# A change to a kernel

A Trainium2 kernel in raw Bass. Each change is traced through the code before it is run; then its result is given, and at the end why.

## The inputs

From the reference program:

~~~python
D_MODEL = 1024
BATCH = 1
SEQ = 256
DEPTH = 1
GROUP_HEADS = 4
HEAD_DIM = 64
GROUP_WIDTH = GROUP_HEADS * HEAD_DIM
N_GROUPS = 4
D_MIX = N_GROUPS * GROUP_WIDTH
IN_SIZES = (GROUP_WIDTH, GROUP_WIDTH, GROUP_WIDTH, GROUP_WIDTH, GROUP_HEADS, GROUP_HEADS, GROUP_WIDTH, GROUP_WIDTH, GROUP_WIDTH, GROUP_WIDTH, GROUP_WIDTH, GROUP_WIDTH, GROUP_WIDTH, GROUP_WIDTH, GROUP_WIDTH, GROUP_WIDTH)
N_IN = sum(IN_SIZES)
MLSTM_F_OFFSET = 4 * GROUP_WIDTH + GROUP_HEADS
MLSTM_CHUNK = 64
HGRN_CHUNK = 64
SCONV_WIDTH = 3
MOBA_BLOCK = 256
MOBA_TOPK = 3
MOBA_QCHUNK = 32
REL_BUCKETS = 32
REL_MAX_DIST = 128
N_MEM = 256
CROSS_HEADS = 4
CROSS_HEAD_DIM = 128
CROSS_WIDTH = CROSS_HEADS * CROSS_HEAD_DIM
D_FF = 2816
FFN_CONV_WIDTH = 3
RMS_EPS = 1e-6
NEG_BIG = -1e30
FOX_HEADS = 8
NSA_HEADS = 8
NSA_GROUPS = 2
NSA_HPG = NSA_HEADS // NSA_GROUPS
BRANCH_WIDTH = 512
N_BRANCH = 2
N_NSA_BRANCH = 3
ROPE_DIM = HEAD_DIM // 4
ROPE_THETA = 500000.0
Q_BLOCK = 128
CMP_LEN = 32
def setup_inputs(seed=0):
    out = dict(first_inputs(seed))
    for name, value in second_inputs(seed + 1).items():
        if name != "x":
            out[name + "_2"] = value
    return out
def setup_inputs(seed=0):
    import zlib
    import numpy as np
    out = dict(_drawn_inputs(seed))
    spreads = {}
    factors = {'mlstm_norm': 3.443,
     'hgrn_norm': 3.324,
     'ffn_conv_b': 8.0,
     'norm_mix_2': 8.0,
     'fox_f_bias_2': 64.0,
     'nsa_cmp_pos_2': 8.0,
     'norm_ffn_2': 8.0,
     'peer_u_2': 2.932,
     'norm_final_2': 8.122}
    for name, (base, spread) in spreads.items():
        noise = np.random.default_rng([zlib.crc32(name.encode()), seed]).standard_normal(out[name].shape)
        drawn = base * np.exp(spread * noise) if base else spread * noise
        out[name] = jnp.asarray(drawn.astype(out[name].dtype))
    for name, factor in factors.items():
        out[name] = (out[name] * factor).astype(out[name].dtype)
    return out
~~~

## The kernel

This version passes the check below. Parts that the changes do not touch are left out, as marked.

~~~python
from contextlib import ExitStack
import numpy as np
import concourse.bass as bass
from concourse import mybir
P = 128
T = 256
NT = T // P
DM = 1024
KC = DM // P
PC = 1024
NR = 4
NB = 4
HD = 64
# ... lines 14 to 28 left out
GW = 256
# ... lines 30 to 107 left out
def jobs():
    out = []
    n = {}
    def job(name, sem):
        n[sem] = n.get(sem, 0) + 1
        out.append((name, sem, n[sem]))
# ... lines 114 to 225 left out
JOBS = jobs()
JOB = {name: n for n, (name, _, _) in enumerate(JOBS)}
def build(nc, a):
    with ExitStack() as ctx:
        sems = {}
        def S(name):
            if name not in sems:
                sems[name] = ctx.enter_context(nc.semaphore(name))
            return sems[name]
        BASE = -(-nc.sbuf_base // 32) * 32
        def sb(name, at, n, dt=F32):
# ... lines 237 to 241 left out
        at = 176 + wide
# ... lines 243 to 245 left out
        halves = sb("halves", at + NR * PC, 2 * NR * PC, F32R).rearrange("p (s r n) -> p s r n", s=2, r=NR)
        hi, lo = halves[:, 0], halves[:, 1]
# ... lines 248 to 257 left out
        ring = ctx.enter_context(nc.psum_tensor("ring", [P, NB, 512], F32))[:]
        acc = ctx.enter_context(nc.psum_tensor("acc", [P, NT, 2, 512], F32))[:]
        accf = acc.rearrange("p t n c -> p t (n c)")
# ... lines 261 to 278 left out
        x = pl.take(NT * DM).rearrange("p (t d) -> p t d", t=NT)
        const = pl.take(NCONST - 256)
        xn = pl.take(NT * DM).rearrange("p (t d) -> p t d", t=NT)
        tmp = pl.take(DM)
        gain = pl.take(DM)
        att = pl.take(3 * 1024)
        attS, attP, attT = (att[:, k * 1024:(k + 1) * 1024].rearrange("p (b n) -> p b n", b=2) for k in range(3))
        squared = att[:, 0:DM]
        root_rows = tmp[:, 0:T].rearrange("p (t n) -> p t n", t=NT)
        root_T = tmp[:, T:2 * T]
# ... lines 289 to 299 left out
        r1 = pl.take(4 * NT * GW).rearrange("p (k t n) -> p k t n", k=4, t=NT)
        RR = {"hi": r1[:, 0], "av": r1[:, 1], "mo": r1[:, 2], "hg": r1[:, 3]}
        rows1 = pl.take(7 * GW)
# ... lines 303 to 307 left out
        ya = pl.take(NT * GW).rearrange("p (t n) -> p t n", t=NT)
# ... lines 309 to 311 left out
        hmo = pl.take(2 * NT * GW)
        hm, ho = (hmo[:, k * NT * GW:(k + 1) * NT * GW].rearrange("p (t n) -> p t n", t=NT) for k in range(2))
# ... lines 314 to 318 left out
        memr = area[:, pl.at - NT * DM:pl.at].rearrange("p (t d) -> p t d", t=NT)
        pad = pl.take(2 * 258).rearrange("p (k t) -> p k t", k=2)
        oc = hgD
        relv = gain[:, 0:512]
# ... lines 323 to 351 left out
        mg = pl.take(NT * 2 * DM).rearrange("p (t b n) -> p t b n", t=NT, b=2)
# ... lines 353 to 367 left out
        turned_routes = acc[:, 0, 1, 0:3 * P].rearrange("p (k t) -> p k t", k=3)
# ... lines 369 to 379 left out
        xkeep = nc.dram_tensor("xkeep", [P, NT * DM], F32).ap()
        ahead = nc.dram_tensor("ahead", [AHEAD, P, T], F32).ap()
        ss, rms_x, rms, rstd = small[:, 0:4], small[:, 4:6], small[:, 6:8], small[:, 8:10]
# ... lines 383 to 400 left out
            def link(ins, name=chain):
                counts[name] = counts.get(name, 0) + 1
                ins.then_inc(S(name), 1)
                eng.wait_ge(S(name), counts[name])
# ... lines 405 to 408 left out
        def _(sp):
            sp.dma_start(x[:, 0, :], a["x"][0, 0:P]).then_inc(S("ld_x0"), 16)
            sp.dma_start(fixc, a["consts"][:, 0:256]).then_inc(S("ld_const"), 16)
            def load(q, b):
                sp.dma_start(raw[:, b, :], a["wstream"][q]).then_inc(S(f"raw{b}"), 16)
# ... lines 414 to 419 stand in the diff
                    for b in range(NR):
                        sp.wait_ge(S("lo_ready"), NR * i + b + 1)
                        load(NR * i + NR + b, b)
            for q in range(NR + max(rounds, 0) * NR, npiece):
                sp.wait_ge(S("lo_ready"), q - NR + 1)
                load(q, q % NR)
            sp.wait_ge(S("ex_coef"), AHEAD + 2)
            sp.dma_start(x.rearrange("p t d -> p (t d)"), xkeep).then_inc(S("x_back"), 16)
# ... lines 428 to 434 stand in the diff
        def _(pe):
            mm = nc.tensor.matmul
            def bank(name):
                n = JOB[name]
                if n >= NB:
                    _, sem, value = JOBS[n - NB]
                    pe.wait_ge(S(sem), value)
# ... lines 442 to 462 left out
            def norm_T(k):
                banks = [(acc[:, j // 2, j % 2, :] if k else bank(("xn", k, j))).rearrange("p (i t) -> p i t", i=2)
                         for j in range(4)]
                for t in range(NT):
                    for c in range(KC):
                        if c % 4 == 0:
                            pe.wait_ge(S("xn_ready"), 2 * (NT * k + t) + 1 + c // 4)
                        ins = nc.tensor.transpose(banks[c // 2][:, c % 2, t * P:(t + 1) * P], xn[:, t, c * P:(c + 1) * P],
                                                  ident)
                        if t and c % 2:
                            if k:
# ... lines 474 to 481 stand in the diff
                        c = 4 * h + i
                        ins = nc.tensor.transpose(b[:, i * P:(i + 1) * P], x[:, t, c * P:(c + 1) * P], ident)
                    done(ins, ("xn", k, t, h))
            def proj_unscaled(key, k, X=X2):
                banks = [acc[:, 0, j, 0:T] for j in range(2)]
                pe.wait_ge(S("xnh_ready"), 8 + 2 * (k - 1))
# ... lines 488 to 493 stand in the diff
                        ins = mm(banks[j], wh, X[0][:, c, :], start=c == 0, stop=False)
                        if c == 0 and j == 0 and q > 0:
                            ins.then_inc(S("piece_free"), 1)
                        mm(banks[j], wl, X[0][:, c, :], start=False, stop=False)
# ... lines 498 to 507 left out
            def root_row(k):
                pe.wait_ge(S("root_rows"), k - 2)
                pe.wait_ge(S("acc_free"), NT * ((0, 0, 0, 2, 3, 6)[k]))
                for t in range(NT):
                    ins = nc.tensor.transpose(acc[:, 1, 0, t * P:(t + 1) * P], root_rows[:, t, :], ident)
                ins.then_inc(S("root_turned"), 1)
            def proj_fresh(name, key, k):
                b = (bank(name) if k else acc[:, 0, 0, :]).rearrange("p (k t) -> p k t", k=2)
# ... lines 516 to 547 left out
            def proj_R(name, key):
                b = bank(name).rearrange("p (t n) -> p t n", t=2)
                (q0, r0), (q1, r1_) = piece(key, 0), piece(key, 1)
                for t in range(NT):
                    tok = slice(t * P, (t + 1) * P)
# ... lines 553 to 559 left out
            def proj_acc(use, keys, src, need=None, hooks={}):
                pieces = [(key, k) for key in keys for k in range(2)]
                last = len(pieces) - 1
                def products(c, q, r, t, free):
                    for n in range(2):
                        tok = slice(t * P, (t + 1) * P)
                        ins = mm3(acc[:, t, n, :], (src[0][:, c, tok], src[1][:, c, tok]),
# ... lines 567 to 572 left out
                for group in groups:
                    held = {}
                    for t in range(NT):
                        for c in group:
# ... lines 577 to 580 left out
                            if c == 0 and use > 1:
                                pe.wait_ge(S("acc_free"), NT * (use - 2) + t + 1)
# ... lines 583 to 585 left out
            def wide(out, key, k, done=None, free=None, tiles=range(NT)):
                q, r = piece((key[0], key[1] + k // 2), k % 2)
                for t in tiles:
                    tok = slice(t * P, (t + 1) * P)
# ... lines 590 to 595 left out
            def merge_quarter(j, k, tiles=range(NT), free=None):
                if k == 0 and j >= 2:
                    pe.wait_ge(S("merge_gated"), j - 1)
                wide(lambda t: acc[:, t, j % 2, :], ("merge", 2 * j), k,
# ... lines 600 to 605 left out
            def rows_to_T(name, src, c0, n=2):
                b = bank(name).rearrange("p (c t) -> p c t", c=2)
                for ci in range(n):
                    for t in range(NT):
                        ins = nc.tensor.transpose(b[:, ci, t * P:(t + 1) * P],
                                                  src[:, t, (c0 + ci) * P:(c0 + ci + 1) * P], ident)
                done(ins, name)
            def tile_to_T(name, src, t):
                b = bank(name)
                for c in range(4):
                    ins = nc.tensor.transpose(b[:, c * P:(c + 1) * P], src[:, t, c * P:(c + 1) * P], ident)
                done(ins, name)
            def score(u):
# ... lines 619 to 623 left out
                tok = slice(t * P, (t + 1) * P)
# ... lines 625 to 674 left out
            def attention(units, u0):
                steps = len(units) + (2 if units is ATT1 else 0)
                for i in range(steps):
                    if i < len(units):
                        score(u0 + i)
                    if units is ATT1 and i < len(MEM):
# ... lines 681 to 684 left out
                        else:
                            for k in range(2 * i - 4, 2 * i - 2):
                                wide(lambda t: acc[:, t, 0, :], ("cv", 0), k, lambda ins, t: ins.then_inc(S("cv_done"), 1))
# ... lines 688 to 732 left out
            def level(lv):
                pe.wait_ge(S("hg_x"), lv + 1)
                for t in range(NT):
                    b = bank(("hG", lv, t))
                    for h in EVEN_ODD[4]:
                        if h == 1:
                            fence(ins)
                        r = slice((h % 2) * HD, (h % 2) * HD + HD)
# ... lines 741 to 747 left out
            ML = [(0, [0, 1], slice(0, T)), (0, [2, 3], slice(0, T)), (1, [0, 1, 2, 3], slice(P, T))]
# ... lines 749 to 780 left out
            for h in EVEN_ODD[4]:
                if h == 1:
                    fence(ins)
                r = slice((h % 2) * HD, (h % 2) * HD + HD)
# ... lines 785 to 828 left out
            def mixed(t, c):
                if t == 0 and c % 2 == 0:
                    if c == 2:
                        pe.wait_ge(S("conv_split"), 1)
                    else:
# ... lines 834 to 840 stand in the diff
                score(len(ATT1))
            proj_T(("cq", 1), ("cq", 1), X2, first_scores)
            cross_attention(len(ATT1))
            def cross_out_T():
                pe.wait_ge(S("att_out"), len(ATT1) + len(ATT2))
                tile_to_T(("coT", 1), oc, 1)
            def crossed(t, c):
                if c == 0:
# ... lines 849 to 855 stand in the diff
            for f in range(2, FC):
                proj_T(("up", f), ("up", f))
            def gated(t, c):
# ... lines 859 to 865 stand in the diff
                    proj_unscaled(key, 4)
                else:
                    proj_T(("T2", i), key)
                if i == 0:
# ... lines 870 to 893 left out
            for j in range(2):
                for k in range(2):
                    q, r = piece(("cw1", j), k)
                    for i in range(8):
                        lp = 8 * k + i
                        rows = halves[:, :, r, i * P:(i + 1) * P]
# ... lines 900 to 904 left out
            pe.wait_ge(S("acc_free"), NT * 3)
# ... lines 906 to 949 left out
            proj_acc(4, [("branch", i) for i in range(2)], X2, branched(0),
                     {(0, 2): last_scores, (1, 0): lambda: pv(len(UNITS) - 1), (1, 2): lambda: sparse_T(0),
                      (1, 3): lambda: sparse_T(1)})
            proj_acc(5, [("branch", i) for i in range(2, 4)], (XH[:, 4:8], XL[:, 4:8]), branched(2),
                     {(1, 2): lambda: merged_T(0, 0), (1, 3): lambda: merged_T(0, 1)})
            proj_acc(6, [("wout", i) for i in range(4)], X2, merged,
                     {(0, 3): lambda: merged_T(1, 0), (1, 0): lambda: merged_T(1, 1), (1, 7): lambda: tile_T(5, 0)})
            tile_T(5, 1)
            proj_unscaled(("pq", 0), 5, (UH, UL))
            for i in range(1, 8):
                proj_T(("pq", i), ("pq", i), (UH, UL))
                if i == 1:
                    root_row(5)
            pe.wait_ge(S("first_copied5"), 2)
            pe.wait_ge(S("pq_copied"), 7)
# ... lines 965 to 972 left out
            pe.wait_ge(S("acc_free"), NT * 6)
            pe.wait_ge(S("xe_ready"), 1)
            def hidden_ahead(n, k, chunks=range(KC)):
# ... lines 976 to 979 left out
                o = acc[:, k % 2, 0, 0:T]
# ... lines 981 to 1006 left out
            for q in range(NB):
                _, sem, value = JOBS[n0 - NB + q]
                if sem != "pad_free":
                    pe.wait_ge(S(sem), value)
# ... lines 1011 to 1035 left out
            def spread(n, b, q, r, start=False, stop=False):
                pe.wait_ge(S("lo_ready"), q + 1)
                pe.wait_ge(S("ex_coef"), n + 3)
                for t in range(NT):
                    if start:
                        pe.wait_ge(S("early_gelu"), AHEAD + 1 + t)
                    tok = slice(t * P, (t + 1) * P)
                    for n_ in range(2):
                        v = part(r, lambda z: z[:, n_ * 512:(n_ + 1) * 512])
                        o = acc[:, t, n_, :]
# ... lines 1046 to 1070 left out
        def _(act):
# ... lines 1072 to 1075 left out
            def root_of(src, t, out, sem="act_step"):
                at = ss[:, t:t + 1] if out is rms else ss[:, NT + t:NT + t + 1]
                link(A(squared, src, ACT.Square, accum_out=at), sem)
                link(A(out[:, t:t + 1], at, ACT.Sqrt, scale=1.0 / DM, bias=eps), "rms")
            def x_root(k, t):
                act.wait_ge(S("x_half"), 4 * (k - 2) + 2 * t + 2)
                root_of(x[:, t, :], t, rms_x)
            def acc_root(use, t):
                for n in range(2):
                    act.wait_ge(S("acc_ready"), 4 * (use - 1) + 2 * t + n + 1)
                    i = 2 * t + n
                    link(A(squared[:, 0:512], acc[:, t, n, :], ACT.Square, accum_out=sbank[:, i:i + 1]), "acc_squared")
                act.wait_ge(S("half_mean"), NT * (use - 1) + t + 1)
                link(A(rms[:, t:t + 1], sbank[:, 2 * t + 1:2 * t + 2], ACT.Sqrt, scale=1.0 / DM, bias=half_mean[:, t:t + 1]),
                     "rms")
            def first_copy(k, j, dst):
                act.wait_ge(S("first_done"), 2 * (k - 2) + j + 1)
                link(A(dst, acc[:, 0, j, 0:T], ACT.Copy), f"first_copied{k}")
# ... lines 1094 to 1097 left out
            def tile_XH(k, g, X):
                for t in range(NT):
                    for h in range(2):
                        b = got(act, ("xn", k, t, h))
                        for i in range(4):
                            c = 4 * h + i
                            ins = A(X[:, c, t * P:(t + 1) * P], b[:, i * P:(i + 1) * P], ACT.Copy, scale=C(g, c))
# ... lines 1105 to 1108 left out
            def round_piece(q, r):
# ... lines 1110 to 1112 left out
                A(hi[:, r, :], raw[:, r, :], ACT.Copy).then_inc(S("hi_ready"), 1)
# ... lines 1114 to 1121 left out
            def norm_T(k, g):
                for j in range(4):
                    if k:
                        act.wait_ge(S("opened"), j + 2)
                    b = (acc[:, j // 2, j % 2, :] if k else got(act, ("xn", k, j))).rearrange("p (i t) -> p i t", i=2)
                    for i in range(2):
                        c = 2 * j + i
                        ins = A(XH[:, c, :], b[:, i, :], ACT.Copy, scale=C(g, c))
                    link(ins, "xnh_ready")
            def turned(name, c):
                b = got(act, name).rearrange("p (c t) -> p c t", c=2)
                link(A(XH[:, c:c + 2, :], b, ACT.Copy), "xh_ready")
            def turned_tile(name, c, t):
                b = got(act, name).rearrange("p (c t) -> p c t", c=4)
                link(A(XH[:, c:c + 4, t * P:(t + 1) * P], b, ACT.Copy), "xh_ready")
            def copy_job(name, dst, sem, func=ACT.Copy):
                b = got(act, name)
                link(A(dst, b[:, 0:dst.free_size()] if dst.ndim == 2 else
                       b.rearrange("p (k t) -> p k t", k=2)[:, :, 0:dst.shape[2]], func), sem)
            def merge_copy(j):
                for t in range(NT):
                    act.wait_ge(S("merge_done"), NT * j + t + 1)
                    ins = A(mg[:, t, j // 2, (j % 2) * 512:(j % 2) * 512 + 512], acc[:, t, j % 2, :], ACT.Copy,
                            scale=rstd_x[:, t:t + 1])
# ... lines 1146 to 1153 left out
            def turned_weights(u):
# ... lines 1155 to 1160 left out
                link(A(attT[0:k, u % 2, 0:m], b[0:k, 0:m], ACT.Copy), "att_turned")
# ... lines 1162 to 1173 left out
            def attention(units, u0):
                for i in range(len(units) + 1):
# ... lines 1176 to 1183 left out
                    if units is ATT3 and i == 0:
                        link(A(cvr[0:NCMP].rearrange("p g d -> p (g d)"), got(act, ("cv2",))[0:NCMP, 0:P], ACT.Copy),
                             "cv2_done")
                    if units is ATT1:
# ... lines 1188 to 1192 left out
                        if i == 3:
                            for t in range(NT):
                                act.wait_ge(S("cv_done"), t + 1)
                                ins = A(cv[:, t, :], acc[:, t, 0, :], ACT.Copy)
# ... lines 1197 to 1212 left out
            def load_gain(k, dst):
                act.dma_start(dst, bass.AP(a["gains"].tensor, k * DM, [[0, P], [1, DM]])).then_inc(S("ld_gain"), 16)
            act.wait_ge(S("eps_ready"), 1)
            root_ready()
# ... lines 1217 to 1224 stand in the diff
            norm_T(0, "g_mix")
            link(A(gwh, cols[:, COLS["wg1"][0]:COLS["wg1"][0] + 320], ACT.Copy), "gwh_ready")
            act.wait_ge(S("ld_mem"), 16)
            for t in range(NT):
                root_of(memr[:, t, :], t, rms)
            def input_copy(i):
# ... lines 1231 to 1233 left out
                b = (got(act, ("T1", i)) if i else acc[:, 0, 0, :]).rearrange("p (k t) -> p k t", k=2)
                if name in ("mk", "ak"):
                    if i == 3:
                        act.wait_ge(S("pad_zero"), 4)
                    for h in range(4):
                        r = slice((h % 2) * HD, (h % 2) * HD + HD)
# ... lines 1240 to 1259 left out
            link(A(gi[0:4, 2, :], gi[0:4, 2, :], ACT.Exp, scale=-1.0))
# ... lines 1261 to 1265 left out
            link(A(relv[0:4, :], got(act, ("bias",))[0:4, :], ACT.Copy), "relvec_copied")
# ... lines 1267 to 1272 left out
            link(A(gi[0:4, 3, :], gi[0:4, 7, :], ACT.Exp, scale=-1.0), "ml_em")
            level_exp(1)
            input_copy(3)
            for n in range(4, 11):
# ... lines 1277 to 1280 left out
                if n == 6:
                    act.wait_ge(S("relrow_out"), 16)
                    act.dma_start(relvec, bass.AP(relrow.tensor, 0, [[512, 4], [0, P], [1, 512]])
# ... lines 1284 to 1286 left out
            for h in range(4):
                for tt, tile_, n in ((0, rel0, 128), (1, rel1, 256)):
                    act.dma_start(tile_[:, h, :], bass.AP(relvec.tensor, h * P * 512 + 255 - tt * P, [[511, P], [1, n]])
                                  ).then_inc(S("ld_rel"), 16)
            load_gain(0, gain)
# ... lines 1292 to 1312 left out
            load_gain(1, gain)
# ... lines 1314 to 1325 left out
            load_gain(2, gain)
# ... lines 1327 to 1329 left out
            for f in range(1, FC + 3):
# ... lines 1331 to 1334 left out
                if f <= FC:
# ... lines 1336 to 1339 left out
                    link(A(fa[:, g % 2, :], gpad[:, g % 2, 0:256], ACT.Identity, scale=C("fconv", g), bias=C("fb", g)), "ff_first")
# ... lines 1341 to 1344 left out
                if f >= 3:
                    g = f - 3
                    act.wait_ge(S("ff_prod"), g + 1)
                    link(A(hidh[:, g, :], ht[:, g % 2, :], ACT.Copy), "ff_hid")
# ... lines 1349 to 1356 left out
            for i in range(7):
                feed(T2[i])
                if i == 1:
# ... lines 1360 to 1363 left out
                    link(A(cb[0:8, 1, :], cb[0:8, 1, :], ACT.Exp, scale=-1.0))
                    link(A(cb[0:8, 1, :], cb[0:8, 1, :], ACT.Ln, bias=1.0), "fox_ln")
                if i == 3:
                    link(A(ng, got(act, ("ngT",))[:, 0:64].rearrange("p (t n) -> p t n", t=NT)[:, :, 8:32], ACT.Copy), "ng_ready")
# ... lines 1368 to 1372 left out
            for t in range(NT):
                link(A(fv[:, t, :], got(act, ("fv", t)), ACT.Copy, scale=rstd_x[:, t:t + 1]), "r2_copied")
            feed(("vv",))
            b = got(act, ("vv",)).rearrange("p (t n) -> p t n", t=NT)
            for t in range(NT):
                ins = A(vv[:, t, :], b[:, t, :], ACT.Copy, scale=rstd_x[:, t:t + 1])
# ... lines 1379 to 1381 left out
            link(A(crow.rearrange("p j s n -> p (j s n)"), got(act, ("crow",))[0:2 * NCMP], ACT.Copy), "crow_copied")
# ... lines 1383 to 1388 left out
            link(A(ckc[:, 0, 0:30], got(act, ("ck2",))[:, 0:30], ACT.Copy), "ck2_done")
# ... lines 1390 to 1399 left out
            def merged_T(i):
                link(A(XH[:, 4 * (i % 2):4 * (i % 2) + 4, i // 2 * P:(i // 2 + 1) * P],
                       got(act, ("mT", i)).rearrange("p (c t) -> p c t", c=4), ACT.Copy), "mTh_ready")
# ... lines 1403 to 1413 left out
            for i in range(8):
# ... lines 1415 to 1423 left out
                if i == 4:
                    act.wait_ge(S("xs_ready"), 1)
                    link(A(XH, xs, ACT.Copy), "xeh_ready")
            for t in range(NT):
                for q in range(4):
                    b = got(act, ("ps", t, q))
                    link(A(ps[:, t, 4 * q:4 * q + 4, :].rearrange("p k n -> p (k n)"), b, ACT.Copy,
                           scale=rstd_x[:, t:t + 1]), "ps_copied")
# ... lines 1432 to 1434 left out
            def activate_ahead(m, k, i):
# ... lines 1436 to 1438 left out
                A(early[:, k % 2, :], acc[:, k % 2, 0, 0:T], ACT.Gelu).then_inc(S("early_gelu"), 1)
                act.wait_ge(S("early_gelu"), n + 3)
                act.dma_start(ahead[bass.ds(n, 1)].rearrange("o p t -> (o p) t"), early[:, k % 2, :]
# ... lines 1442 to 1463 left out
            with act.Fori(0, AHEAD_TABLE // 4) as i:
                for j in range(4):
                    for q in (2 * j, 2 * j + 1):
                        g = 8 * i + q
                        act.wait_ge(S("hot_used"), g + 3)
                        A(table[:, bass.ds(4 * g, 4), :], ring[:, q % NB, :].rearrange("p (t n) -> p t n", t=4),
                          ACT.Copy).then_inc(S("tabled"), 1)
# ... lines 1471 to 1477 left out
            def gel_load(n, b):
                act.dma_start(gel[:, b, :], ahead[bass.ds(n - 2, 1)].rearrange("o p t -> (o p) t")
# ... lines 1480 to 1509 left out
            load_gain(3, gain)
# ... lines 1511 to 1517 left out
            root_ready()
            for t in range(NT):
                for h in range(2):
# ... lines 1521 to 1529 stand in the diff
            link = stepper(pool, "pool_step")
            link(G.memset(sel4, 0.0), "row_zero")
            link(G.memset(gi[:, 6, :], 0.0), "row_zero")
# ... lines 1533 to 1556 left out
            G.tensor_copy(foxh[32:40, 1, :, 1, :], decays(5)).then_inc(S("fox_rows"), 1)
        @block.vector
        def _(dve):
            link = stepper(dve, "dve_step")
# ... lines 1561 to 1570 stand in the diff
                    half = slice(h * DM // 2, (h + 1) * DM // 2)
                    ins = ts(xn[:, t, half], src[:, t, half], rstd[:, t:t + 1], None, ALU.mult)
                    ins.then_inc(S("xn_ready"), 1)
            def normed(src, root):
                for t in range(NT):
                    normed_tile(src, root, t)
            def rest_norm(k, g):
                for j in range(4):
                    if k:
                        dve.wait_ge(S("opened"), j + 2)
                    b = (acc[:, j // 2, j % 2, :] if k else got(dve, ("xn", k, j))).rearrange("p (i t) -> p i t", i=2)
                    dve.wait_ge(S("xnh_ready"), 4 * k + j + 1)
                    for i in range(2):
                        c = 2 * j + i
                        ins = stt(out=XL[:, c, :], in0=b[:, i, :], scalar=C(g, c),
                                  in1=XH[:, c, :].bitcast(F32), op0=ALU.mult, op1=ALU.subtract)
                    link(ins, "xT_ready")
            def tile_XL(k, g, X):
                for t in range(NT):
                    for h in range(2):
# ... lines 1591 to 1595 left out
                        for i in range(4):
                            c, tok = 4 * h + i, slice(t * P, (t + 1) * P)
                            ins = stt(out=X[1][:, c, tok], in0=b[:, i * P:(i + 1) * P], scalar=C(g, c),
                                      in1=X[0][:, c, tok].bitcast(F32), op0=ALU.mult, op1=ALU.subtract)
                        link(ins, "xT_ready")
            def x_inverse():
                for t in range(NT):
                    roots[0] += 1
                    dve.wait_ge(S("rms"), roots[0])
                    ins = V.reciprocal(rstd_x[:, t:t + 1], rms_x[:, t:t + 1])
# ... lines 1606 to 1608 left out
            def turned_roots(k):
                dve.wait_ge(S("root_turned"), k - 2)
                link(V.tensor_copy(root_T, acc[:, 1, 0, 0:T]), "root_copied")
            def rest_turned(name, c, sem):
# ... lines 1613 to 1615 left out
                link(tt(XL[:, c:c + 2, :], b, XH[:, c:c + 2, :].bitcast(F32), ALU.subtract), sem)
            def rest_tile(name, c, t, sem):
# ... lines 1618 to 1620 left out
                at = (slice(None), slice(c, c + 4), slice(t * P, (t + 1) * P))
                link(tt(XL[at], b, XH[at].bitcast(F32), ALU.subtract), sem)
# ... lines 1623 to 1631 left out
                remainder(q, q % NR)
                remainder(q + 1, (q + 1) % NR)
            def joint(use, key):
                dve.wait_ge(S("ld_gain"), 16 * use)
# ... lines 1636 to 1650 stand in the diff
                m = len(heads)
                b = got(dve, ("score", u))[:, 0:m * n].rearrange("p (h s) -> p h s", h=m)
                if u >= 2:
                    dve.wait_ge(S("att_exp"), u - 1)
                o = attS[:, u % 2, 0:m * n].rearrange("p (h s) -> p h s", h=m)
                scale = HD ** -0.5
# ... lines 1657 to 1664 left out
                else:
                    link(stt(out=o, in0=b, scalar=scale, in1=bias, op0=ALU.mult, op1=ALU.add), "att_scaled")
                link(V.tensor_reduce(amx[:, u % 4, 0:m], o, AX.X, ALU.max, negate=True), "att_max")
            def weighted(u):
# ... lines 1669 to 1672 left out
                link(V.reciprocal(ars[:, 0:m], asum[:, u % 4, 0:m]))
# ... lines 1674 to 1681 left out
                at = slice(heads[0] * d, (heads[0] + m) * d)
# ... lines 1683 to 1703 left out
            def attention(units, u0):
                for i in range(len(units) + 2):
                    if i < len(units):
                        maxima(u0 + i)
                    if units is ATT3 and i == 0:
                        link(tt(ckc[:, 1, 0:30], got(dve, ("crot",))[:, 0:30], K("sinc"), ALU.mult), "crot_done")
                        link(tt(ckc[:, 0, 0:30], ckc[:, 0, 0:30], K("cosc"), ALU.mult))
                        for g in range(2):
                            at, c = slice(g * HD, g * HD + HD), slice(g * NCMP, (g + 1) * NCMP)
                            ins = tt(ckc[at, 2, c], ckc[at, 0, c], ckc[at, 1, c], ALU.add)
                        link(ins, "cmpk_ready")
                    if units is ATT1:
                        if i < len(MEM):
                            feed(MEM[i])
                        if i == 0:
                            head_norm(0, hm, rows1[:, 5 * GW:6 * GW], RR["mo"])
                        if i == 1:
                            head_norm(1, ho, rows1[:, 6 * GW:7 * GW], RR["hg"])
# ... lines 1722 to 1735 left out
            def head_sums(k, src):
                s8 = src.rearrange("p t (h d) -> p (t h) d", h=4)
                sq = tmp[:, 0:512].rearrange("p (k d) -> p k d", k=8)
# ... lines 1739 to 1741 left out
            def head_norm(k, src, g, gates):
                s8 = src.rearrange("p t (h d) -> p (t h) d", h=4)
                dve.wait_ge(S("hn_rt"), k + 1)
                link(V.reciprocal(hnm[k], hnr[k]))
                link(tt(s8, s8, hnm[k].unsqueeze(2).to_broadcast([P, 8, HD]), ALU.mult))
                link(tt(src, src, g.unsqueeze(1).to_broadcast([P, NT, GW]), ALU.mult))
                dve.wait_ge(S("gates_ready"), 1)
                link(tt(src, src, gates, ALU.mult), "hn_done")
# ... lines 1750 to 1758 left out
            normed(memr, rms)
# ... lines 1760 to 1780 left out
            link(V.reciprocal(lbw[:, 4:6], lbw[:, 2:4]))
# ... lines 1782 to 1824 left out
            def row_copy(i):
                name = R1[i][0]
                b = got(dve, ("R1", i)).rearrange("p (t n) -> p t n", t=2)
                bias = rows1[:, i * GW:(i + 1) * GW]
                if name == "mv":
                    for t in range(NT):
                        ins = tt(v1[:, t, :, 0:HD], b[:, t, :].rearrange("p (h d) -> p h d", h=4),
                                 bias.rearrange("p (h d) -> p h d", h=4), ALU.add)
                        link(ins, "r1_copied" if t else "dve_step")
                else:
                    link(tt(RR[name], b, bias.unsqueeze(1).to_broadcast([P, NT, GW]), ALU.add), "r1_copied")
# ... lines 1836 to 1841 left out
            dve.wait_ge(S("ld_rows1"), 16)
# ... lines 1843 to 1854 left out
            def mlstm_arg(u):
                s, heads, n = ML[u]
                b = got(dve, ("mD", u))
                for i, h in enumerate(heads):
                    ins = stt(out=EW[:, u % 2, i * n:(i + 1) * n], in0=b[:, i * n:(i + 1) * n], scalar=rc[:, 0, s, h:h + 1],
                              in1=K("maskT", 0, n), op0=ALU.add, op1=ALU.add)
                link(ins, "ml_arg")
            def mlstm_weight(u):
                dve.wait_ge(S("ml_exp"), u + 1)
                link(stt(out=WT[:, u, :], in0=got(dve, ("mQK", u)), scalar=HD ** -0.5, in1=EW[:, u % 2, :],
# ... lines 1865 to 1871 left out
            for c in range(2):
                o = yc[:, c, :]
                link(ts(o, pad[:, c, 0:256], C("sconv", c), None, ALU.mult))
                link(stt(out=o, in0=pad[:, c, 1:257], scalar=C("sconv", 2 + c), in1=o, op0=ALU.mult, op1=ALU.add))
                link(stt(out=o, in0=pad[:, c, 2:258], scalar=C("sconv", 4 + c), in1=o, op0=ALU.mult, op1=ALU.add))
            link(tt(yc, yc, TT["cb"], ALU.mult), "dve_step")
# ... lines 1878 to 1885 left out
            for t in range(NT):
                b = got(dve, ("mO", t))[:, 0:260].rearrange("p (h d) -> p h d", h=4)
                link(stt(out=den[:, 0:4], in0=b[:, :, 64], scalar=-1.0, in1=rc[:, 1, t, :], op0=ALU.mult, op1=ALU.max))
                link(tt(den[:, 0:4], b[:, :, 64], den[:, 0:4], ALU.max))
                link(V.reciprocal(den[:, 4:8], den[:, 0:4]))
                link(tt(hm3[:, t], b[:, :, 0:HD], den[:, 4:8].unsqueeze(2).to_broadcast([P, 4, HD]), ALU.mult), "ml_h")
            head_sums(0, hm)
            for t in range(NT):
                link(V.tensor_copy(ho[:, t, :], got(dve, ("hO", t))[:, 0:GW]), "hg_out")
# ... lines 1895 to 1920 left out
            def gate_scaled(g):
                if g:
                    b = got(dve, ("up", g))
                else:
                    dve.wait_ge(S("first_done"), 3)
                    b = acc[:, 0, 0, :]
                link(tt(gpad[:, g % 2, 2:258], b[:, 0:T], root_T, ALU.mult), "ff_gate")
            gate_scaled(0)
            for f in range(1, FC + 3):
# ... lines 1930 to 1935 left out
                if f <= FC:
# ... lines 1937 to 1939 left out
                    link(stt(out=o, in0=p[:, 1:257], scalar=C("fconv", 22 + g), in1=o, op0=ALU.mult, op1=ALU.add))
                    link(stt(out=o, in0=p[:, 2:258], scalar=C("fconv", 44 + g), in1=o, op0=ALU.mult, op1=ALU.add),
                         "ff_conv")
                if 2 <= f <= FC + 1:
# ... lines 1944 to 1947 left out
                    else:
                        dve.wait_ge(S("first_done"), 4)
                        b = acc[:, 0, 1, 0:T]
# ... lines 1951 to 1968 left out
            def column_scaled(i):
                if i == 0:
                    for k in range(2):
                        dve.wait_ge(S("first_done"), 5 + k)
                        b = acc[:, 0, k, 0:T]
# ... lines 1974 to 1977 left out
                if i < 4:
                    c = 2 * (i % 2)
                    for e in range(2):
                        p = slice(e * HD, (e + 1) * HD)
                        ins = tt(foxh[p, i // 2, c:c + 2, e, :], b[p], rows(b, p), ALU.mult)
                else:
                    ins = tt(t2[:, 2 * i - 8:2 * i - 6, :], b, rows(b, slice(0, P)), ALU.mult)
# ... lines 1985 to 2001 left out
            for j, name in enumerate((("kc",), ("vc",))):
                feed(name)
                b = got(dve, name).rearrange("p (k t) -> p k t", k=2)
                low, high = slice(0, HD), slice(HD, P)
# ... lines 2006 to 2011 left out
            for j in range(2):
                for half in range(2):
                    v = kc2[:, j].rearrange("p g (a l e) -> p e l a g", l=8, e=2)[:, 0, :, half:half + NCMP, :]
                    at = slice(8 * half, 8 * half + 8)
# ... lines 2016 to 2023 left out
            def roped(i):
# ... lines 2025 to 2031 left out
                else:
                    dve.wait_ge(S("key_zero"), 3)
                    for g in range(2):
                        at = slice(g * HD, g * HD + HD)
# ... lines 2036 to 2044 left out
            def gate_branch(br, t, sides=(0, 1)):
                dve.wait_ge(S("acc_ready"), 4 * (3 + br) + 2 * t + 2)
                if br == 0:
                    o = mg[:, t, 0, :]
                    link(tt(o, o, accf[:, t, :], ALU.mult), "acc_free")
                    return
                for h in sides:
                    o, s = (mg[:, t, k, h * 512:(h + 1) * 512] for k in (1, 0))
                    link(tt(o, o, acc[:, t, h, :], ALU.mult), "acc_free" if h else "dve_step")
                    link(tt(s, s, o, ALU.add), "merged")
            def rest_merged(i):
                b = got(dve, ("mT", i)).rearrange("p (c t) -> p c t", c=4)
                dve.wait_ge(S("mTh_ready"), i + 1)
                at = (slice(None), slice(4 * (i % 2), 4 * (i % 2) + 4), slice(i // 2 * P, (i // 2 + 1) * P))
# ... lines 2059 to 2081 left out
            for t in range(NT):
                for h in range(2):
                    half = slice(h * 512, (h + 1) * 512)
                    dve.wait_ge(S("acc_ready"), 4 * 5 + 2 * t + h + 1)
                    link(tt(x[:, t, half], x[:, t, half], acc[:, t, h, :], ALU.add), "x_half")
                if t == 0:
                    take(("pq", 0), 0)
            dve.nop().then_inc(S("acc_free"), NT)
# ... lines 2090 to 2112 left out
            for t in range(NT):
# ... lines 2114 to 2183 left out
                link(V.reciprocal(wrec, wsum))
# ... lines 2185 to 2188 left out
            for g0, g1 in ((0, 2), (2, T // 32)):
                with dve.Fori(g0, g1) as i:
                    for j in range(8):
                        dve.wait_ge(S("hot_used"), 8 * i + j + 1)
                        for k in range(4):
                            def at(r):
                                return rT[:, r, bass.ds(32 * i + (4 * j + k), 1)]
                            ts(hot[:, j % 2, 0, k, :], K("iota"), at(0), at(2), ALU.is_equal, ALU.mult)
                        tt(hot[:, j % 2, 1], K("iota").unsqueeze(1).to_broadcast([P, 4, NKEY]),
                           rT[:, 1, bass.ds(32 * i + 4 * j, 4)].unsqueeze(2).to_broadcast([P, 4, NKEY]), ALU.is_equal
# ... lines 2199 to 2207 left out
            def coefficients(n, b, src=None, column=None):
                g = gel[:, b, :]
                tt(g, g if src is None else src, table[:, :, bass.ds(n if column is None else column, 1)].rearrange("p t o -> p (t o)"), ALU.mult).then_inc(S("ex_step"), 1)
# ... lines 2211 to 2246 left out
            dve.wait_ge(S("ex_coef"), NKEY + 2)
            dve.wait_ge(S("x_back"), 16)
            for t in range(NT):
                for h in range(2):
# ... lines 2251 to 2265 stand in the diff
        at, w = CONST[name]
        c[:v.shape[0], at:at + w] = v.reshape(v.shape[0], w)
    p = np.arange(P)
    put("ident", np.eye(P, dtype=np.float32))
# ... lines 2270 to 2294 left out
    def rope(pos):
        ang = pos.astype(np.float32)[:, None] * inv[None, :]
        cos, sin = np.ones((P, len(pos)), np.float32), np.zeros((P, len(pos)), np.float32)
        for g in range(2):
            for half in range(2):
                at = 64 * g + 8 * half
# ... lines 2301 to 2320 left out
def layout(inp):
# ... lines 2322 to 2334 left out
    def two_chunks(w, i):
        return chunked(w[256 * i:256 * i + 256], slice(None))
# ... lines 2337 to 2384 left out
    v = f["peer_v_2"][0].reshape(NKEY, NKEY, DM).transpose(1, 0, 2)
# ... lines 2386 to 2389 left out
        at, w = COLS[name]
# ... lines 2391 to 2394 left out
    put("b1", np.concatenate([col(b[o:o + GW]) for _, o in T1], axis=1))
# ... lines 2396 to 2409 left out
    rows1 = np.concatenate([b[o:o + GW] for _, o in R1] + [f["mlstm_norm"][0], f["hgrn_norm"][0]])
    gains = np.stack([f["norm_mix_post"][0], f["norm_cross_post"][0], f["norm_ffn_post"][0], f["norm_final_2"]])
    keys = f["peer_subkeys_2"][0].transpose(3, 0, 1, 2).reshape(P, -1)
    return {"x": f["x"], "mem": f["mem"], "consts": constants(), "cols": cols, "wstream": ws,
            "rows1": rows1, "gains": gains, "keys": keys}
def kernel(**inputs):
# ... lines 2416 to 2421 left out
    a["out"] = nc.dram_tensor("out", (1, T, DM), F32, kind="ExternalOutput").ap()
    build(nc, a)
    return run_bass_kernel_spmd(nc, [arrays], core_ids=[0]).results[0]["out"]
~~~

## The check

Each version is built for the chip and then run in the instruction-level simulator with its race detector on. The run must end, and the outputs must be finite and agree with the reference within bounds. A version can fail by a data race, a semaphore race, a deadlock, NaN or inf, wrong values, a read of memory that it has not written, or a refusal by the build. The simulator fills memory that was never written with NaN and refuses most reads of bytes that still belong to an earlier tile. The race detector takes semaphore waits and drains, with what follows from them, as order. Queue order serves between TensorE's matmuls and transposes, except in the row-tile case below; on another engine it does not order a compute instruction's write after an earlier compute instruction's read, whatever the distance. It also counts as data races, when nothing orders them, two engines on one PSUM bank and 32-partition quadrant, reads included; two matmuls from different row tiles of one tiling mode into one bank and quadrant; and two Pool instructions in which different Q7 cores both read or both write the same 16 partitions, the cores being counted from each operand's start partition. A wait on an engine's compute instruction covers its earlier compute instructions. Most reads of SBUF or PSUM bytes last written under another tensor's name are refused, padding included.

## Change 1, to the kernel above

~~~diff
--- before.py
+++ after.py
@@ -414,6 +414,9 @@
             for q in range(min(NR, npiece)):
                 load(q, q)
             sp.dma_start(const, a["consts"][:, 256:NCONST]).then_inc(S("ld_masks"), 16)
+            sp.wait_ge(S("rms"), 1)
+            sp.dma_start(memr, a["mem"].rearrange("o (t p) d -> p (o t) d", p=P)).then_inc(S("ld_mem"), 16)
+            sp.dma_start(rows1, bass.AP(a["rows1"].tensor, 0, [[0, P], [1, 7 * GW]])).then_inc(S("ld_rows1"), 16)
             rounds = npiece // NR - 1
             if rounds > 0:
                 with sp.Fori(0, rounds) as i:
@@ -428,7 +431,10 @@
             for t in range(NT):
                 for h in range(2):
                     half = slice(h * 512, (h + 1) * 512)
-                    sp.wait_ge(S("out_rows"), 2 * t + h + 1)
+                    if h == 0:
+                        sp.wait_ge(S("out_rows"), t + 1)
+                    else:
+                        sp.wait_ge(S("acc_squared"), 16 + t + 1)
                     sp.dma_start(a["out"][0, t * P:(t + 1) * P, half], x[:, t, half]).then_inc(S("stored"), 16)
             sp.wait_ge(S("stored"), 32 * NT)
         @block.tensor
@@ -474,8 +480,8 @@
                                 ins.then_inc(S("opened"), 1)
                             else:
                                 done(ins, ("xn", k, c // 2))
-            def tile_T(k, t):
-                for h in range(2):
+            def tile_T(k, t, halves=(0, 1)):
+                for h in halves:
                     b = bank(("xn", k, t, h))
                     pe.wait_ge(S("x_half"), 4 * (k - 2) + 2 * t + h + 1)
                     for i in range(4):
@@ -488,6 +494,8 @@
                 for j in range(2):
                     q, r = piece(key, j)
                     for c in range(KC):
+                        if j == 0 and c == 4:
+                            tile_T(k, 1, (1,))
                         if j == 0:
                             pe.wait_ge(S("xh_chunk"), 8 * (k - 2) + c + 1)
                         wh, wl = part(r, lambda z: z[:, c * P:(c + 1) * P])
@@ -834,7 +842,7 @@
                         pe.wait_ge(S("yT_ready"), 1 if c == 0 else 3)
             pe.wait_ge(S("ckv_copied"), 3)
             proj_acc(1, [("mix", i) for i in range(4)], X2, mixed, {(0, 2): block_attention_T, (1, 7): lambda: tile_T(2, 0)})
-            tile_T(2, 1)
+            tile_T(2, 1, (0,))
             proj_unscaled(("cq", 0), 2)
             def first_scores():
                 pe.wait_ge(S("first_copied2"), 2)
@@ -849,7 +857,7 @@
                     pe.wait_ge(S("coT_ready"), t + 1)
             proj_acc(2, [("co", i) for i in range(2)], X2, crossed,
                      {(0, 2): lambda: pv(len(ATT1) + len(ATT2) - 1), (0, 3): cross_out_T, (1, 3): lambda: tile_T(3, 0)})
-            tile_T(3, 1)
+            tile_T(3, 1, (0,))
             proj_unscaled(("up", 0), 3)
             proj_T(("up", 1), ("up", 1))
             root_row(3)
@@ -859,7 +867,7 @@
                 if t == 0:
                     pe.wait_ge(S("ffn_hidden"), c + 1)
             proj_acc(3, [("down", i) for i in range(FC // 2)], (hidh, hidl), gated, {(1, FC - 1): lambda: tile_T(4, 0)})
-            tile_T(4, 1)
+            tile_T(4, 1, (0,))
             T2 = [("fq", 0), ("fq", 1), ("fk", 0), ("fk", 1), ("nq", 0), ("nq", 1), ("kk",)]
             for i, key in enumerate(T2):
                 if i == 0:
@@ -1217,8 +1225,6 @@
             for t in range(NT):
                 act.wait_ge(S(f"ld_x{t}"), 16)
                 root_of(x[:, t, :], t, rms_x)
-            act.dma_start(memr, a["mem"].rearrange("o (t p) d -> p (o t) d", p=P)).then_inc(S("ld_mem"), 16)
-            act.dma_start(rows1, bass.AP(a["rows1"].tensor, 0, [[0, P], [1, 7 * GW]])).then_inc(S("ld_rows1"), 16)
             for q in range(2):
                 round_piece(q, q)
             act.wait_ge(S("ld_cols"), 16)
@@ -1521,9 +1527,13 @@
                     act.wait_ge(S("x_half"), 16 + 2 * t + h + 1)
                     link(A(squared[:, 0:512], x[:, t, h * 512:(h + 1) * 512], ACT.Square,
                            accum_out=sbank[:, 2 * t + h:2 * t + h + 1]), "acc_squared")
+            for t in (0, 1):
                 act.wait_ge(S("half_mean"), 6 + t + 1)
                 link(A(rms[:, t:t + 1], sbank[:, 2 * t + 1:2 * t + 2], ACT.Sqrt, scale=1.0 / DM, bias=half_mean[:, t:t + 1]),
                      "rms")
+            for t in range(NT):
+                act.wait_ge(S("x_half"), 20 + t + 1)
+                link(A(x[:, t, 512:DM], acc[:, t, 1, :], ACT.Copy, scale=rstd[:, t:t + 1]), "acc_squared")
         @block.gpsimd
         def _(pool):
             G = nc.gpsimd
@@ -1561,10 +1571,10 @@
             V = nc.vector
             tt, ts, stt = V.tensor_tensor, V.tensor_scalar, V.scalar_tensor_tensor
             roots = [0]
-            def inverse(t, src):
+            def inverse(t, src, sem="dve_step"):
                 roots[0] += 1
                 dve.wait_ge(S("rms"), roots[0])
-                link(V.reciprocal(rstd[:, t:t + 1], src[:, t:t + 1]))
+                link(V.reciprocal(rstd[:, t:t + 1], src[:, t:t + 1]), sem)
             def normed_tile(src, root, t):
                 inverse(t, root)
                 for h in range(2):
@@ -1636,15 +1646,20 @@
                 for t in range(NT):
                     at = 4 * (use - 1) + 2 * t
                     dve.wait_ge(S("acc_squared"), at + 1)
-                    link(tt(tmp[:, 0:512], acc[:, t, 0, :], gain[:, 0:512], ALU.mult))
                     link(ts(half_mean[:, t:t + 1], sbank[:, 2 * t:2 * t + 1], 1.0 / DM, EPS, ALU.mult, ALU.add), "half_mean")
-                    dve.wait_ge(S("acc_squared"), at + 2)
-                    link(tt(tmp[:, 512:DM], acc[:, t, 1, :], gain[:, 512:DM], ALU.mult), "acc_free")
-                    inverse(t, rms)
-                    for h in range(2):
+                    def gained(h):
+                        half = slice(h * 512, (h + 1) * 512)
+                        dve.wait_ge(S("acc_squared"), at + h + 1)
+                        link(tt(tmp[:, half], acc[:, t, h, :], gain[:, half], ALU.mult), "acc_free" if h else "dve_step")
+                    def added(h):
                         half = slice(h * 512, (h + 1) * 512)
                         link(stt(out=x[:, t, half], in0=tmp[:, half], scalar=rstd[:, t:t + 1], in1=x[:, t, half],
                                  op0=ALU.mult, op1=ALU.add), "x_half")
+                    gained(0)
+                    inverse(t, rms)
+                    added(0)
+                    gained(1)
+                    added(1)
                     remainder(2 * SLOT_AT[key] + 2 + t, (2 * SLOT_AT[key] + 2 + t) % NR)
             def maxima(u):
                 kind, t, heads, n = UNITS[u]
@@ -2251,15 +2266,15 @@
                     half = slice(h * 512, (h + 1) * 512)
                     dve.wait_ge(S("acc_ready"), 4 * 6 + 2 * t + h + 1)
                     link(tt(x[:, t, half], x[:, t, half], acc[:, t, h, :], ALU.add), "x_half")
+            dve.wait_ge(S("ld_gain"), 64)
+            for t in range(NT):
                 dve.wait_ge(S("acc_squared"), 12 + 2 * t + 1)
                 link(ts(half_mean[:, t:t + 1], sbank[:, 2 * t:2 * t + 1], 1.0 / DM, EPS, ALU.mult, ALU.add), "half_mean")
-            dve.wait_ge(S("ld_gain"), 64)
+                link(tt(acc[:, t, 1, :], x[:, t, 512:DM], gain[:, 512:DM], ALU.mult))
             for t in range(NT):
-                inverse(t, rms)
-                for h in range(2):
-                    half = slice(h * 512, (h + 1) * 512)
-                    link(stt(out=x[:, t, half], in0=x[:, t, half], scalar=rstd[:, t:t + 1], in1=gain[:, half],
-                             op0=ALU.mult, op1=ALU.mult), "out_rows")
+                inverse(t, rms, "x_half")
+                link(stt(out=x[:, t, 0:512], in0=x[:, t, 0:512], scalar=rstd[:, t:t + 1], in1=gain[:, 0:512],
+                         op0=ALU.mult, op1=ALU.mult), "out_rows")
 def constants():
     c = np.zeros((P, NCONST), np.float32)
     def put(name, v):
~~~

### Trace

1. Hunks in order.
- SP start: `memr` and `rows1` loads arrive, behind `sp.wait_ge(S("rms"), 1)`; semaphores `ld_mem`, `ld_rows1`.
- SP end: the store of half 1 waits on `acc_squared` 16 + t + 1; half 0 waits on `out_rows` t + 1.
- `tile_T`: gains a `halves` argument.
- `proj_unscaled`: at j == 0, c == 4 it calls `tile_T(k, 1, (1,))`.
- Three call sites become `(0,)`: k = 2, 3, 4.
- ACT start: the two loads leave.
- ACT end: roots get their own loop; a new copy goes from `acc[:, t, 1, :]` to `x[:, t, 512:DM]`.
- `inverse`: gains a `sem` argument.
- `joint`: reordered into gained(0), inverse, added(0), gained(1), added(1).
- DVE end: a gain product goes into `acc[:, t, 1, :]`; `x_half` is incremented by the inverse; `out_rows` comes once per tile.

2. SP loads. Can the wait for `rms` block the weight ring? The first root on ACT needs `ld_x0` and `eps_ready`. The x[0] load is the first SP instruction, so the wait depends on nothing behind it on SP. `x[:, 1, :]` is loaded elsewhere and the first root does not need it. Each of the two semaphores still gets one increment of 16. The consumers `act.wait_ge(S("ld_mem"), 16)` and `dve.wait_ge(S("ld_rows1"), 16)` remain. The destinations are the same bytes as before, at the kernel's start. No fault appears in the printed lines.

3. `joint`, use = 1, t = 0, so at = 0. DVE waits for `acc_squared` 1, makes `half_mean`, then gained(0) reads bank (0,0), which ACT has finished squaring. Inverse needs `rms`. On ACT `acc_root` squares both halves without needing anything from DVE, then waits for `half_mean` 1, already given, so there is no cycle. added(0) increments `x_half` to 1. gained(1) waits for `acc_squared` 2 and increments `acc_free`; added(1) raises `x_half` to 2. For t = 1 the counts end at `x_half` 4 and `acc_free` 2. Use 3, t = 1 has at = 10 and waits for 11 and 12. Values and totals match the earlier code.

4. `acc_free` used to come before both `x_half` increments of a tile. Does `proj_unscaled` open `acc[:, 0, j]` too soon? For k = 2 its first matmul waits on `xh_chunk`, and before it `tile_T(2, 1, (0,))` waits for `x_half` 4*0 + 2 + 0 + 1 = 3. Value 3 comes from tile 1's added(0), which follows every tile 0 read of `acc[:, 0, :]` through links. Both banks used, (0,0) and (0,1), belong to tile 0. `root_row`, which writes (1,0), has its own `acc_free` wait. That suspicion is closed by the wait for 3.

5. The deferred half at k = 2. The call at c == 4 sits before the wait for `xh_chunk` 5, so the chunks of the second half are transposed before PE needs them. `bank(("xn", 2, 1, 1))` waits for the reader of the job four places before. `proj_unscaled` itself uses `acc` and no ring bank, so the ring order (xn,2,1,0), (xn,2,1,1) is kept. Matmuls to `acc` are interrupted by transposes into another bank, so their `start` bits there are not touched. The same holds for k = 3 and k = 4, whose call sites became `(0,)`.

6. Every caller of `proj_unscaled` gets the new call, so each needs a matching `(0,)`. The callers are ("cq",0) with k = 2, ("up",0) with k = 3, key with k = 4, and `proj_unscaled(("pq", 0), 5, (UH, UL))`. Before the last stands `tile_T(5, 1)`, in the kernel text. PE hunks end at the one around 859 to 865, and the next is in ACT at 1217. That line is therefore unchanged and runs with `halves=(0, 1)`.

7. Following k = 5. `tile_T(5, 1)` transposes h = 0, then h = 1: `b = bank(("xn", 5, 1, 1))`, wait for `x_half` 4*3 + 2 + 1 + 1 = 16, four transposes, `done`. Then `proj_unscaled` runs c = 0 to 3, waiting for `xh_chunk` 25 to 28. At c == 4, before the wait for 29, it calls `tile_T(5, 1, (1,))`. `JOB` gives the same n, so the same ring bank and the same wait on job n - 4, already met. The wait for `x_half` 16 is met too. Four transposes write the bank again, and `done` is applied a second time.

8. Who reads that bank? ACT's `tile_XH` does, for t = 1, h = 1: `A(X[:, c, ...], b[:, i * P:(i + 1) * P], ...)` for c = 4 to 7, after `got`. DVE's `tile_XL` reads the same `b` with `stt`. Does anything make PE wait for those reads? The only PE waits between the first `done` and the second write are `lo_ready`-like waits inside `piece`, and `xh_chunk` up to 28, chunks 0 to 3. The rest of chunks 4 to 7 is what counts 29 to 32 are for; the exact increment lines of `xh_chunk` are left out. The release of job n is waited for by job n + 4, not by n itself. Hence PE writes one bank and quadrants while ACT and DVE read them, with no order. The PSUM page of the Trainium skill states that TensorE writing while ScalarE or VectorE reads one bank and quadrant is a collision, whatever the addresses.

9. The second `done`. Its body is left out, so whether it refuses a repeated name or shifts a count cannot be seen. If it increments a job count, every later `got` for that count passes one job early, so readers of later jobs under that count would also race with PE. The values rewritten in the bank are the same x rows, so wrong values are not the first effect.

10. Output end. `x_half` stands at 12 after three joints, 16 after the use 6 adds, 20 after the final adds. `inverse(t, rms, "x_half")` makes 21 and 22, which ACT waits for. `acc_squared` stands at 12 + 4 = 16, then 17 and 18, as SP waits. The product into `acc[:, t, 1, :]` follows all the `acc_ready` waits; it reads x from SBUF and writes fp32 PSUM, which VectorE may do. ACT reads it after 20 + t + 1. Tile 1's product precedes both inverses. ACT's overwrite of `x[:, t, 512:DM]` follows DVE's read and its own square. DVE's write of half 0 follows the wait for `acc_squared` 12 + 2t + 1. `half_mean` goes to 7 and 8 and ACT waits for 6 + t + 1. No cycle, no conflict.

11. Weighing. The joint reordering, moved loads and output split hold. The k = 5 call site transposes half 1 of tile 1 twice, the second time over a bank its readers have not released. That conflict is present on every schedule, and a data race is forecast. A refusal hidden in the left-out `done` is the lesser possibility.

Verdict before the run: it fails with a data race (chance of passing: 4 in 100).

### Result

The version failed with a data race.

~~~text
PsumBankConflict: PSUM bank conflict (core 0): PE WRITE(ring) and the earlier Activation READ(ring) both use PSUM bank 3, partitions 0-31, and nothing orders them: the earlier instruction is Activation instruction #585 and engine PE is only synchronized with Activation instructions through #581.
Prior Instruction I-7879 : ACT Activation out=[dt.float32r@sb_unh_64_set+1920:[[2048, 128], [1, 128]]] in=[dt.float32@ring_set+1920:[[2048, 128], [1, 128]], 0, dt.float32@sb_cols_50_set+67:[[768, 128], [1, 1]], 0] func=ActivationFunctionType.Copy  update:S[xh_chunk]++1
Current Instruction I-4824 :  PE Matmult wait:S[x_half]>=16 out=[dt.float32@ring_set+1536:[[2048, 128], [1, 128]]] in=[dt.float32@sb_fixc_51_set:[[256, 128], [1, 128]], dt.float32@sb_area_59_set+1536:[[34984, 128], [1, 128]]] start_tensor_calc=True stop_tensor_calc=True is_transpose=True tile_size=(128, 128) tile_position=(0, 0) 
~~~

## Trying a fix

Steps 6 to 8 found it. The message's PE write into `ring` bank 3 with `S[x_half]>=16` is that second h = 1 transpose, starting at c = 4; the prior Activation read at +1920 is `tile_XH` copying c = 7 of tile 1. `tile_T(5, 1)` missed the `(0,)` given to its siblings.

~~~diff
--- before.py
+++ after.py
@@ -963,5 +963,5 @@
             proj_acc(6, [("wout", i) for i in range(4)], X2, merged,
                      {(0, 3): lambda: merged_T(1, 0), (1, 0): lambda: merged_T(1, 1), (1, 7): lambda: tile_T(5, 0)})
-            tile_T(5, 1)
+            tile_T(5, 1, (0,))
             proj_unscaled(("pq", 0), 5, (UH, UL))
             for i in range(1, 8):
~~~

Each half of tile 1 is now transposed once at k = 5, in job order, and `done` is applied once. The remaining wait for `x_half` 15 still follows both DVE adds that read tile 0's accumulator banks, so opening `acc[:, 0, j]` stays ordered. The same pattern at k = 2, 3 and 4 ran before the failure. The risk left is in the output end, which the failing run did not reach; its counts of 21, 22 and 17, 18 agree on paper. Chance of passing: 86 in 100.

The patched version passed the check.

The run bears out the forecast, the output end's counts included. The patch cures the fault: one write of tile 1, half 1 stays, inside `proj_unscaled`, and no wait is added. It gives up nothing of the change, since k = 5 now gets the deferral that k = 2, 3 and 4 have. No other printed call site of `tile_T` needs mending. The patched version was not run on a chip, and no hunk was tested alone.

## Why change 1 failed

The rule that decides the case is in the check's statement and on the PSUM page of the Trainium skill: two engines may not use one bank and quadrant unordered. Before the change `tile_T(5, 1)` wrote each half once, and the wait in `bank` held back only the job four places later. A chip would be harmed where the accesses overlap: a collision error, with reads that can come back wrong (not run).

The trace in hindsight. The forecast was right. Steps 6 to 8 decided it. Step 8 is false in "The only PE waits between the first `done` and the second write are `lo_ready`-like waits": the second call also makes the `bank` wait and the wait for `x_half` 16, as step 7 had said, both already met. It also omits the printed wait for `xnh_ready`, 8 + 2 * 4 = 16, at the head of `proj_unscaled`; by the message no wait made there orders PE past #581. The message shows `xh_chunk` raised by the copy that it names, and that the build did not refuse the doubled `done`. Step 9 rested on that unseen body; what it does to job counts stays unknown. The patched version's run found no fault in what steps 2, 3, 4, 5 and 10 had passed, in the simulator.

To carry over. When part of a helper's work moves into another helper, list every caller of the receiving helper and check that each gave up that part. A wait that protects a bank's next job does not protect a second write under the same job.
